# Ordering of the one-hot slot table between its two DVE uses in the chunked expert loop

A Trainium2 kernel in raw Bass, reviewed for correctness before it was run.

## The reference

~~~python
import jax, jax.numpy as jnp
from jax import lax
import numpy as np
D_MODEL = 1024
BATCH = 1
SEQ = 256
DEPTH = 1
DEC_BATCH = 8
DEC_SEQ = 4
PAST_LEN = 2048
PAGE_SIZE = 128
POOL_WINDOWS = (2, 4, 8, 16)
POOL_GROUPS = 4
POOL_GROUP_DIM = D_MODEL // 8
D_POOL = POOL_GROUPS * POOL_GROUP_DIM
POOL_BUF = 16 - 1
RET_HEADS = 4
RET_DK = D_MODEL // 8
RET_DV = D_MODEL // 4
D_RET_K = RET_HEADS * RET_DK
D_RET_V = RET_HEADS * RET_DV
RET_CHUNK = 128
ROPE_BASE = 10000.0
IN_WIDTHS = (D_POOL, D_RET_K, D_RET_K, D_RET_V, D_RET_V, D_MODEL, D_MODEL)
D_IN = D_POOL + 2 * D_RET_K + 2 * D_RET_V + 2 * D_MODEL
N_EXPERTS = 64
TOP_K = 8
N_GROUPS = 8
TOPK_GROUPS = 4
D_EXPERT = D_MODEL // 4
ROUTED_SCALE = 2.5
N_MOD = 6
EPS = 1e-6
kernel_name = "hybrid_pool_retention_moe_decode_step"
def rmsnorm(x, g):
    xf = x.astype(jnp.float32)
    y = xf * lax.rsqrt(jnp.mean(xf * xf, axis=-1, keepdims=True) + EPS)
    return (y * g.astype(jnp.float32)).astype(x.dtype)
def modulate(h, shift, scale):
    return h * (1 + scale[:, None, :]) + shift[:, None, :]
def split_columns(z):
    outs, off = [], 0
    for w in IN_WIDTHS:
        outs.append(z[..., off:off + w])
        off += w
    return outs
def rotary(x, pos):
    half = x.shape[-1] // 2
    inv = jnp.power(ROPE_BASE, -jnp.arange(half, dtype=jnp.float32) / half)
    ang = pos.astype(jnp.float32)[:, None] * inv[None, :]
    cos = jnp.cos(ang)[None, :, None, :]
    sin = jnp.sin(ang)[None, :, None, :]
    xf = x.astype(jnp.float32)
    x1, x2 = xf[..., :half], xf[..., half:]
    return jnp.concatenate([x1 * cos - x2 * sin, x1 * sin + x2 * cos], axis=-1).astype(x.dtype)
def pool_mix(u_ext, start_pos, L):
    B = u_ext.shape[0]
    uf = u_ext.astype(jnp.float32)
    cs = jnp.concatenate([jnp.zeros((B, 1, D_POOL), jnp.float32), jnp.cumsum(uf, axis=1)], axis=1)
    pos = start_pos + jnp.arange(L, dtype=jnp.int32)
    outs = []
    for gi, w in enumerate(POOL_WINDOWS):
        lo, hi = gi * POOL_GROUP_DIM, (gi + 1) * POOL_GROUP_DIM
        win = cs[:, POOL_BUF + 1:POOL_BUF + 1 + L, lo:hi] - cs[:, POOL_BUF + 1 - w:POOL_BUF + 1 - w + L, lo:hi]
        cnt = jnp.minimum(w, pos + 1).astype(jnp.float32)
        outs.append(win / cnt[None, :, None])
    mean = jnp.concatenate(outs, axis=-1)
    return (mean - uf[:, POOL_BUF:]).astype(u_ext.dtype)
def retention_scan(S0, q, k, v, log_g, chunk):
    B, L, H, _ = q.shape
    nc = L // chunk
    idx = jnp.arange(chunk, dtype=jnp.float32)
    diff = idx[:, None] - idx[None, :]
    causal = diff >= 0
    intra = jnp.where(causal[None], jnp.exp(log_g[:, None, None] * jnp.maximum(diff, 0.0)[None]), 0.0)
    q_dec = jnp.exp(log_g[None, :] * (idx[:, None] + 1.0))
    k_dec = jnp.exp(log_g[None, :] * (chunk - 1.0 - idx[:, None]))
    s_dec = jnp.exp(log_g * chunk)
    def to_chunks(t):
        return t.reshape(B, nc, chunk, *t.shape[2:]).swapaxes(0, 1)
    def step(S, qkv):
        qc, kc, vc = qkv
        qf, kf, vf = qc.astype(jnp.float32), kc.astype(jnp.float32), vc.astype(jnp.float32)
        scores = jnp.einsum('bchd,bmhd->bhcm', qf, kf) * intra[None]
        inner = jnp.einsum('bhcm,bmhe->bche', scores, vf)
        cross = jnp.einsum('bchd,bhde->bche', qf * q_dec[None, :, :, None], S)
        S_new = s_dec[None, :, None, None] * S + jnp.einsum('bchd,bche->bhde', kf * k_dec[None, :, :, None], vf)
        return S_new, inner + cross
    S_fin, o = lax.scan(step, S0, (to_chunks(q), to_chunks(k), to_chunks(v)))
    o = o.swapaxes(0, 1).reshape(B, L, H, -1)
    return o, S_fin
def token_mixer(h, pool_prefix, S0, start_pos, chunk, log_g,
                w_in, w_pool_group, pool_scale, w_branch_pool, w_branch_ret, w_out):
    B, L, _ = h.shape
    u, q, k, v, g, gate_a, gate_b = split_columns(h @ w_in)
    u_ext = jnp.concatenate([pool_prefix.astype(u.dtype), u], axis=1)
    pm = pool_mix(u_ext, start_pos, L)
    pm = jnp.einsum('blgc,gcd->blgd', pm.reshape(B, L, POOL_GROUPS, POOL_GROUP_DIM), w_pool_group)
    pm = pm.reshape(B, L, D_POOL) * pool_scale
    a = pm @ w_branch_pool
    pos = start_pos + jnp.arange(L, dtype=jnp.int32)
    qh = rotary(q.reshape(B, L, RET_HEADS, RET_DK), pos)
    kh = rotary(k.reshape(B, L, RET_HEADS, RET_DK), pos) * (RET_DK ** -0.5)
    vh = v.reshape(B, L, RET_HEADS, RET_DV)
    o, S_new = retention_scan(S0, qh, kh, vh, log_g, chunk)
    o = o * lax.rsqrt(jnp.mean(o * o, axis=-1, keepdims=True) + EPS)
    o = o.reshape(B, L, D_RET_V).astype(h.dtype)
    r = (jax.nn.silu(g) * o) @ w_branch_ret
    merged = jax.nn.sigmoid(gate_a) * a + jax.nn.sigmoid(gate_b) * r
    return merged @ w_out, u_ext[:, -POOL_BUF:], S_new
def moe(h, w_router, b_router, w_exp_gate, w_exp_up, w_exp_down, w_sh_gate, w_sh_up, w_sh_down):
    T = h.shape[0]
    s = jax.nn.sigmoid(h.astype(jnp.float32) @ w_router.astype(jnp.float32))
    sb = s + b_router.astype(jnp.float32)
    grp_score = lax.top_k(sb.reshape(T, N_GROUPS, N_EXPERTS // N_GROUPS), 2)[0].sum(-1)
    _, gidx = lax.top_k(grp_score, TOPK_GROUPS)
    gmask = jax.nn.one_hot(gidx, N_GROUPS, dtype=jnp.float32).sum(1) > 0
    emask = jnp.repeat(gmask, N_EXPERTS // N_GROUPS, axis=1)
    _, eidx = lax.top_k(jnp.where(emask, sb, -jnp.inf), TOP_K)
    sel = jnp.take_along_axis(s, eidx, axis=1)
    wts = sel / jnp.sum(sel, axis=-1, keepdims=True) * ROUTED_SCALE
    gates = jnp.einsum('tke,tk->te', jax.nn.one_hot(eidx, N_EXPERTS, dtype=jnp.float32), wts)
    def expert_step(acc, ew):
        g_e, wg, wu, wd = ew
        hid = jax.nn.silu(h @ wg) * (h @ wu)
        return acc + g_e[:, None] * (hid @ wd).astype(jnp.float32), None
    acc, _ = lax.scan(expert_step, jnp.zeros((T, D_MODEL), jnp.float32),
                      (gates.T, w_exp_gate, w_exp_up, w_exp_down))
    shared = (jax.nn.silu(h @ w_sh_gate) * (h @ w_sh_up)) @ w_sh_down
    return (acc + shared.astype(jnp.float32)).astype(h.dtype)
def setup_inputs(seed: int = 0) -> dict:
    key = jax.random.key(seed)
    ks = jax.random.split(key, 32)
    nrm = jax.random.normal
    f32 = jnp.float32
    inp = {
        "x_prompt": nrm(ks[0], (BATCH, SEQ, D_MODEL), f32),
        "x_sample": nrm(ks[1], (DEC_BATCH, DEC_SEQ, D_MODEL), f32),
        "c_prompt": nrm(ks[2], (BATCH, D_MODEL), f32),
        "c_sample": nrm(ks[3], (DEC_BATCH, D_MODEL), f32),
        "state_pool": nrm(ks[4], (DEPTH, DEC_BATCH, POOL_BUF, D_POOL), f32),
        "state_ret": 0.5 * nrm(ks[5], (DEPTH, DEC_BATCH, RET_HEADS, RET_DK, RET_DV), f32),
        "w_ada": 0.5 * D_MODEL ** -0.5 * nrm(ks[6], (DEPTH, D_MODEL, N_MOD * D_MODEL), f32),
        "b_ada": 0.01 * nrm(ks[7], (DEPTH, N_MOD * D_MODEL), f32),
        "g_norm1": 1.0 + 0.01 * nrm(ks[8], (DEPTH, D_MODEL), f32),
        "w_in": D_MODEL ** -0.5 * nrm(ks[9], (DEPTH, D_MODEL, D_IN), f32),
        "w_pool_group": POOL_GROUP_DIM ** -0.5 * nrm(ks[10], (DEPTH, POOL_GROUPS, POOL_GROUP_DIM, POOL_GROUP_DIM), f32),
        "pool_scale": 1.0 + 0.1 * nrm(ks[11], (DEPTH, D_POOL), f32),
        "w_branch_pool": D_POOL ** -0.5 * nrm(ks[12], (DEPTH, D_POOL, D_MODEL), f32),
        "w_branch_ret": D_RET_V ** -0.5 * nrm(ks[13], (DEPTH, D_RET_V, D_MODEL), f32),
        "w_out": D_MODEL ** -0.5 * nrm(ks[14], (DEPTH, D_MODEL, D_MODEL), f32),
        "g_norm2": 1.0 + 0.01 * nrm(ks[15], (DEPTH, D_MODEL), f32),
        "w_router": D_MODEL ** -0.5 * nrm(ks[16], (DEPTH, D_MODEL, N_EXPERTS), f32),
        "b_router": 0.01 * nrm(ks[17], (DEPTH, N_EXPERTS), f32),
        "w_exp_gate": D_MODEL ** -0.5 * nrm(ks[18], (DEPTH, N_EXPERTS, D_MODEL, D_EXPERT), f32),
        "w_exp_up": D_MODEL ** -0.5 * nrm(ks[19], (DEPTH, N_EXPERTS, D_MODEL, D_EXPERT), f32),
        "w_exp_down": D_EXPERT ** -0.5 * nrm(ks[20], (DEPTH, N_EXPERTS, D_EXPERT, D_MODEL), f32),
        "w_sh_gate": D_MODEL ** -0.5 * nrm(ks[21], (DEPTH, D_MODEL, D_EXPERT), f32),
        "w_sh_up": D_MODEL ** -0.5 * nrm(ks[22], (DEPTH, D_MODEL, D_EXPERT), f32),
        "w_sh_down": D_EXPERT ** -0.5 * nrm(ks[23], (DEPTH, D_EXPERT, D_MODEL), f32),
        "g_final": 1.0 + 0.01 * nrm(ks[24], (D_MODEL,), f32),
    }
    return inp
def reference(x_prompt, x_sample, c_prompt, c_sample, state_pool, state_ret,
              w_ada, b_ada, g_norm1, w_in, w_pool_group, pool_scale, w_branch_pool,
              w_branch_ret, w_out, g_norm2, w_router, b_router, w_exp_gate, w_exp_up,
              w_exp_down, w_sh_gate, w_sh_up, w_sh_down, g_final):
    B, S, D = x_prompt.shape
    DB, DS, _ = x_sample.shape
    log_g = jnp.log(1.0 - jnp.power(2.0, -5.0 - jnp.arange(RET_HEADS, dtype=jnp.float32)))
    xp, xs = x_prompt, x_sample
    pool_p, ret_p, pool_s, ret_s = [], [], [], []
    for l in range(DEPTH):
        mod_p = (c_prompt @ w_ada[l] + b_ada[l]).reshape(B, N_MOD, D)
        mod_s = (c_sample @ w_ada[l] + b_ada[l]).reshape(DB, N_MOD, D)
        mix_w = (log_g, w_in[l], w_pool_group[l], pool_scale[l], w_branch_pool[l], w_branch_ret[l], w_out[l])
        hp = modulate(rmsnorm(xp, g_norm1[l]), mod_p[:, 0], mod_p[:, 1])
        hs = modulate(rmsnorm(xs, g_norm1[l]), mod_s[:, 0], mod_s[:, 1])
        mp, bp, sp = token_mixer(hp, jnp.zeros((B, POOL_BUF, D_POOL), hp.dtype),
                                 jnp.zeros((B, RET_HEADS, RET_DK, RET_DV), jnp.float32),
                                 0, RET_CHUNK, *mix_w)
        ms, bs, ss = token_mixer(hs, state_pool[l], state_ret[l].astype(jnp.float32),
                                 PAST_LEN, DS, *mix_w)
        xp = xp + mod_p[:, 2][:, None, :] * mp
        xs = xs + mod_s[:, 2][:, None, :] * ms
        pool_p.append(bp)
        ret_p.append(sp.astype(x_prompt.dtype))
        pool_s.append(bs)
        ret_s.append(ss.astype(state_ret.dtype))
        hp2 = modulate(rmsnorm(xp, g_norm2[l]), mod_p[:, 3], mod_p[:, 4])
        hs2 = modulate(rmsnorm(xs, g_norm2[l]), mod_s[:, 3], mod_s[:, 4])
        flat = jnp.concatenate([hp2.reshape(B * S, D), hs2.reshape(DB * DS, D)], axis=0)
        f = moe(flat, w_router[l], b_router[l], w_exp_gate[l], w_exp_up[l], w_exp_down[l],
                w_sh_gate[l], w_sh_up[l], w_sh_down[l])
        xp = xp + mod_p[:, 5][:, None, :] * f[:B * S].reshape(B, S, D)
        xs = xs + mod_s[:, 5][:, None, :] * f[B * S:].reshape(DB, DS, D)
    y_prompt = rmsnorm(xp, g_final)
    y_sample = rmsnorm(xs, g_final)
    new_pool_prompt = jnp.stack(pool_p, axis=0)
    new_ret_prompt = jnp.stack(ret_p, axis=0)
    new_pool_sample = jnp.stack(pool_s, axis=0)
    new_ret_sample = jnp.stack(ret_s, axis=0)
    return (y_prompt, y_sample, new_pool_prompt, new_ret_prompt, new_pool_sample, new_ret_sample)
_drawn_inputs = setup_inputs
def setup_inputs(seed=0):
    import zlib
    import numpy as np
    out = dict(_drawn_inputs(seed))
    spreads = {}
    factors = {}
    for name, (base, spread) in spreads.items():
        noise = np.random.default_rng([zlib.crc32(name.encode()), seed]).standard_normal(out[name].shape)
        drawn = base * np.exp(spread * noise) if base else spread * noise
        out[name] = __import__('jax').numpy.asarray(drawn.astype(out[name].dtype))
    for name, factor in factors.items():
        out[name] = (out[name] * factor).astype(out[name].dtype)
    return out
~~~

## The kernel before

This version failed with a data race:

~~~text
RaceCondition: Single-core race (core 0)
WRITE(oh) without proper synchronization with prior op READ(oh) which is DVE instruction #313, but this WRITE is only synchronized with DVE instructions through #312.
Prior Instruction I-3252 : DVE TensorTensor wait:S[oh_s]>=1 out=[dt.float32@ohg_set:[[384, 128], [1, 384]]] in=[dt.float32@oh_set:[[384, 128], [1, 384]], dt.float32@gatec_set:[[312, 128], [104, 3], [1, 2], [0, 64]]] op=AluOpType.mult  update:S[ohg_s]++1
Current Instruction I-3285 : DVE TensorTensor out=[dt.float32r@oh_set:[[384, 128], [1, 384]]] in=[dt.float32@cst_set+2448:[[2566, 128], [0, 3], [0, 2], [1, 64]], dt.float32@keyc_set:R[DVE_tmp_3290][[312, 128], [104, 3], [1, 2], [0, 64]]] op=AluOpType.is_equal  update:S[oh_s]++1
~~~

Parts that the change does not touch are left out, as marked.

~~~python
from contextlib import ExitStack
import numpy as np
import concourse.bass as bass
from concourse import mybir
ALU = mybir.AluOpType
ACT = mybir.ActivationFunctionType
F32 = mybir.dt.float32
F32R = mybir.dt.float32r
I32 = mybir.dt.int32
AX_X = mybir.AxisListType.X
P = 128
D = 1024
KD = D // P
SEQ, DEC_B, DEC_L = 256, 8, 4
NS = DEC_B * DEC_L
T = SEQ + NS
TOK = [(0, P), (P, P), (SEQ, NS)]
PAST = 2048
WINDOWS = (2, 4, 8, 16)
PB = 15
G = 4
DV = 256
CHUNK = 128
NMOD = 6
NSEQ = 1 + DEC_B
E = 64
NG, EG = 8, 8
DE = 256
SCALE_OUT = 2.5
EPS = 1e-6
BC = 512
RING = 3
LOW = -1e30
C_ID, C_SWAP, C_ONES = 0, P, 2 * P
C_COS = 3 * P
C_SIN = C_COS + T
C_INTRA = C_SIN + T
C_QDEC = C_INTRA + G * P
C_INTRAS = C_QDEC + G * (CHUNK + NS)
C_ICNT = C_INTRAS + G * NS
C_KDEC = C_ICNT + G * 16
C_KDECS = C_KDEC + G
C_ROWB = C_KDECS + G
C_UP = C_ROWB + DEC_B
C_SLOT = C_UP + P
C_ENUM = C_SLOT + 64
C_OVER = C_ENUM + 1
C_FULL = C_OVER + 40
C_QUAD = C_FULL + 4
NC_COLS = C_QUAD + 9
C = 64
KEY0 = 1000.0
MAX_OVER = 36
NCH = E + 40
MIN_Q, MAX_Q = E // 4, (E + MAX_OVER) // 4
Z_U, Z_Q, Z_K, Z_G, Z_A, Z_B = 0, 4, 8, 12, 20, 28
NZ = 36
V_ADA, V_G1, V_G2, V_GF, V_PS = 0, 48, 56, 64, 72
NV = 76
# ... lines 60 to 62 left out
def shape_constants():
# ... lines 64 to 69 left out
    pos = np.concatenate([np.arange(SEQ), np.tile(PAST + np.arange(DEC_L), DEC_B)]).astype(f)
    ang = (np.concatenate([inv, inv])[:, None] * pos[None, :]).astype(f).astype(np.float64)
    c[:, C_COS:C_COS + T] = np.cos(ang)
    c[:, C_SIN:C_SIN + T] = np.sin(ang) * np.where(np.arange(P) < 64, -1.0, 1.0)[:, None]
    lg = log_decays().astype(np.float64)
    ks = P ** -0.5
    m, q = np.arange(P)[:, None], np.arange(P)[None, :]
    ms, qs = np.arange(NS)[:, None], np.arange(NS)[None, :]
    for h in range(G):
        c[:, C_INTRA + h * P:C_INTRA + (h + 1) * P] = np.where(q >= m, np.exp(lg[h] * np.maximum(q - m, 0)), 0) * ks
        c[:NS, C_INTRAS + h * NS:C_INTRAS + (h + 1) * NS] = np.where(
            (qs >= ms) & (qs // DEC_L == ms // DEC_L), np.exp(lg[h] * np.maximum(qs - ms, 0)), 0) * ks
        w = C_QDEC + h * (CHUNK + NS)
        c[:, w:w + CHUNK] = np.exp(lg[h] * (np.arange(CHUNK) + 1.0))[None, :]
        c[:, w + CHUNK:w + CHUNK + NS] = np.exp(lg[h] * (np.arange(NS) % DEC_L + 1.0))[None, :]
        c[:, C_KDEC + h] = np.exp(lg[h] * (CHUNK - 1.0 - np.arange(P))) * ks
        c[:NS, C_KDECS + h] = np.exp(lg[h] * (DEC_L - 1.0 - np.arange(NS) % DEC_L)) * ks
        c[:, C_ICNT + h * 16:C_ICNT + (h + 1) * 16] = 1.0 / np.minimum(WINDOWS[h], np.arange(16) + 1.0)[None, :]
    for b in range(DEC_B):
        c[b * DEC_L:(b + 1) * DEC_L, C_ROWB + b] = 1.0
# ... lines 90 to 101 left out
def build(nc, consts, x_prompt, x_sample, c_prompt, c_sample, state_pool, state_ret, w_ada, b_ada, g_norm1,
# ... lines 103 to 108 left out
    with ExitStack() as ctx:
        def sb(name, shape):
            return ctx.enter_context(nc.sbuf_tensor(name, shape, F32))
        def sb_r(name, shape):
            return ctx.enter_context(nc.sbuf_tensor(name, shape, F32R))
        def sem(name):
            return ctx.enter_context(nc.semaphore(name))
# ... lines 116 to 128 left out
        def mb(name, shape):
            return mixer.enter_context(nc.sbuf_tensor(name, shape, F32))
        ring = mb("ring", [P, RING, KD * BC])
        S = mb("S", [P, G, DEC_B, DV])
# ... lines 133 to 142 left out
        W_GU = KD * 2 * DE
# ... lines 144 to 168 left out
        ids = ctx.enter_context(nc.sbuf_tensor("ids", [1, NCH], I32))
        nquads = ctx.enter_context(nc.sbuf_tensor("nquads", [1, 1], I32))
# ... lines 171 to 179 left out
        LP, LS = SEQ + PB, DEC_L + PB
        PW = G * LP + G * DEC_B * LS
# ... lines 182 to 188 left out
        bank = [ctx.enter_context(nc.psum_tensor(f"bank{i}", [P, 512], F32)) for i in range(8)]
# ... lines 190 to 208 left out
        Z, Y = Tiles(), Tiles()
# ... lines 210 to 236 left out
        Z_END, Y_END = Z.n, Y.n
        mready = [sem(f"mready{i}") for i in range(8)]
        mfree = [sem(f"mfree{i}") for i in range(8)]
        M = Tiles()
# ... lines 241 to 252 left out
        M_B, M_T, M_D, M_A, M_C, M_E, M_PAIR = 0, 1, 2, 4, 6, 8, 16
# ... lines 254 to 269 left out
        S_ = {}
        for name in ("eps", "xT_sq", "h1", "rot", "qd_s", "pm", "kbl", "osq", "sig_ab", "silu_g",
                     "gated", "merged", "x1_sq", "h2", "router_set", "x2_sq", "yT", "gates_s", "yh_s", "sg_s",
                     "sel_s", "no_s", "chunks_s", "tables_s", "oh_s", "ohg_s", "zero_s", "pt_s"):
            S_[name] = sem(name)
        dve_chain = sem("dve_chain")
        N_ADA_A, N_UQK, N_V, N_FM, N_ADA_B = 4, 3, 2, 6, 8
# ... lines 277 to 324 left out
        N_FRONT_STORES = 1 + 2 + 1 + G
# ... lines 326 to 418 left out
        def _(pe):
            def done(ins, r, n):
                ins.then_inc(ready[bk(r, n)], 1)
            def out(r, n):
                return bank[bk(r, n)]
            def sums(r, n, rows, arrive=None):
                fill_wait(pe, r, n)
                for k, row in enumerate(rows):
                    if arrive is not None:
                        pe.wait_ge(arrive, k + 1)
                    last = pe.matmul(out(r, n)[:, 0:T], ones, row, start=(k == 0), stop=(k == len(rows) - 1))
# ... lines 430 to 679 left out
            with pe.Fori(0, turns) as q:
                for s in range(2):
# ... lines 682 to 700 left out
                    m_fill_wait(pe, base + M_T, more)
                    pe.wait_ge(S_["ohg_s"], q * 2 + (s + 1))
                    for t, (t0, w) in enumerate(TOK):
                        last = pe.transpose(mout(base + M_T)[:, t0:t0 + w], ohg[0:w, t, :], ident[0:w, 0:w])
# ... lines 705 to 869 left out
        def _(dve):
# ... lines 871 to 939 left out
                dve.tensor_tensor(cur[0][:, s:G, lo:LP], prev[0][:, s:G, lo:LP], prev[0][:, s:G, lo - sh:LP - sh],
                                  ALU.add)
                for g in range(s, G):
                    last = dve.tensor_tensor(cur[1][:, g, :, lo:LS], prev[1][:, g, :, lo:LS],
                                             prev[1][:, g, :, lo - sh:LS - sh], ALU.add)
                link(last)
                prev = cur
            for t in range(2):
                read_wait(dve, 0, z_tail[t])
            for g in range(G):
                sp_, ss_ = views[g % 2]
                u = zT[:, Z_U + g, :]
                link(dve.tensor_tensor(sp_[:, g, PB:PB + 16], sp_[:, g, PB:PB + 16],
                                       cst[:, C_ICNT + 16 * g:C_ICNT + 16 * (g + 1)], ALU.mult))
                dve.tensor_tensor(u[:, 0:16], sp_[:, g, PB:PB + 16], u[:, 0:16], ALU.subtract)
                dve.scalar_tensor_tensor(u[:, 16:SEQ], sp_[:, g, PB + 16:LP], 1.0 / WINDOWS[g], u[:, 16:SEQ],
                                         ALU.mult, ALU.subtract)
                us = u[:, SEQ:T].rearrange("p (b l) -> p b l", b=DEC_B)
                dve.scalar_tensor_tensor(us, ss_[:, g, :, PB:LS], 1.0 / WINDOWS[g], us, ALU.mult, ALU.subtract)\
                   .then_inc(S_["pm"], 1)
            mod_rows(y_modb, 2 * KD, 4 * KD)
            drain_wait(dve, 1, y_modb)
            dve.wait_ge(S_["pm"], G)
            for t, (t0, w) in enumerate(TOK):
                read_wait(dve, 0, z_kt[t])
                dst, dec = (ktok[:, t, :], C_KDEC) if t < 2 else (ktoks, C_KDECS)
                last = dve.tensor_tensor(dst.rearrange("p (h d) -> p h d", h=G),
                                         src(0, z_kt[t])[0:w, :].rearrange("p (h d) -> p h d", h=G),
                                         bcast(cst[0:w, dec:dec + G], 2, P), ALU.mult)
                freed(last, 0, z_kt[t])
            drain_wait(dve, 0, z_kt[2])
            for b in range(DEC_B):
                last = dve.tensor_scalar(kblk[:, b, :], ktoks, cst[0:NS, C_ROWB + b:C_ROWB + b + 1], None, ALU.mult)
            last.then_inc(S_["kbl"], 1)
            def masked(h):
                n = y_sc[h]
                read_wait(dve, 1, n)
                dve.tensor_tensor(sT[:, h % 2, 0:SEQ].rearrange("p (c q) -> p c q", c=2),
                                  src(1, n)[:, 0:SEQ].rearrange("p (c q) -> p c q", c=2),
                                  bcast(cst[:, C_INTRA + h * P:C_INTRA + (h + 1) * P], 1, 2), ALU.mult)
                freed(dve.tensor_tensor(sT[0:NS, h % 2, SEQ:T], src(1, n)[0:NS, SEQ:T],
                                        cst[0:NS, C_INTRAS + h * NS:C_INTRAS + (h + 1) * NS], ALU.mult), 1, n)
                read_wait(dve, 1, y_s0[h])
                freed(dve.tensor_copy(SP0[:, h, :], src(1, y_s0[h])[:, 0:DV]), 1, y_s0[h])
            for h in range(G + 1):
                if h < G:
                    masked(h)
                if h > 0:
                    g = h - 1
                    read_wait(dve, 1, y_s1[g])
                    drain_wait(dve, 1, y_s0[g])
                    freed(dve.scalar_tensor_tensor(SP0[:, g, :], SP0[:, g, :], s_dec[g], src(1, y_s1[g])[:, 0:DV],
                                                   ALU.mult, ALU.add), 1, y_s1[g])
                    for bp in range(DEC_B // 2):
                        n = y_ss[g][bp]
                        read_wait(dve, 1, n)
                        st = S[:, g, 2 * bp:2 * bp + 2, :].rearrange("p b e -> p (b e)")
                        freed(dve.scalar_tensor_tensor(st, st, s_dec_s[g], src(1, n)[:, :], ALU.mult, ALU.add), 1, n)
            dve.wait_ge(S_["sig_ab"], 1)
            for j in range(KD):
                read_wait(dve, 0, z_a[j])
                a = zT[:, Z_A + j, :]
                freed(dve.tensor_tensor(a, a, src(0, z_a[j])[:, 0:T], ALU.mult), 0, z_a[j])
            dve.wait_ge(S_["silu_g"], 1)
            for h in range(G):
                drain_wait(dve, 1, y_hn[h])
                u = zT[:, Z_U + h, :]
                link(dve.reciprocal(u, u))
                gg = zT[:, Z_G + 2 * h:Z_G + 2 * h + 2, :]
                link(dve.tensor_tensor(gg, gg, bcast(u, 1, 2), ALU.mult))
                for et in range(2):
                    o = zT[:, (Z_Q, Z_K)[et] + h, :]
                    g_ = zT[:, Z_G + 2 * h + et, :]
                    last = dve.tensor_tensor(g_, g_, o, ALU.mult)
                last.then_inc(S_["gated"], 1)
            for j in range(KD):
                read_wait(dve, 0, z_r[j])
                b = zT[:, Z_B + j, :]
                freed(dve.tensor_tensor(b, b, src(0, z_r[j])[:, 0:T], ALU.mult), 0, z_r[j])
                drain_wait(dve, 0, z_r[j])
                drain_wait(dve, 0, z_a[j])
                dve.tensor_tensor(zT[:, Z_A + j, :], zT[:, Z_A + j, :], b, ALU.add).then_inc(S_["merged"], 1)
            def residual(z, k, gate, last_sem):
                read_wait(dve, 0, z)
                m = src(0, z)
                tmp = zT[:, 8 + k, SEQ:T]
                dve.scalar_tensor_tensor(xT[:, k, 0:SEQ], m[:, 0:SEQ], modT[:, gate + k, 0:1], xT[:, k, 0:SEQ],
                                         ALU.mult, ALU.add)
                freed(dve.tensor_tensor(tmp.rearrange("p (b l) -> p b l", b=DEC_B),
                                        m[:, SEQ:T].rearrange("p (b l) -> p b l", b=DEC_B),
                                        bcast(modT[:, gate + k, 1:NSEQ], 2, DEC_L), ALU.mult), 0, z)
                drain_wait(dve, 0, z)
                link(dve.tensor_tensor(xT[:, k, SEQ:T], xT[:, k, SEQ:T], tmp, ALU.add))
                dve.tensor_tensor(zT[:, k, :], xT[:, k, :], xT[:, k, :], ALU.mult).then_inc(last_sem, 1)
            for k in range(KD):
                residual(z_m[k], k, 2 * KD, S_["x1_sq"])
            modulate(V_G2, 3 * KD, 4 * KD, (1, y_n2)).then_inc(S_["h2"], 1)
            dve.wait_ge(stored, 16 * N_FRONT_STORES)
            dve.memset(sc_s[:, :, :], 0.5).then_inc(S_["router_set"], 1)
            for t in range(3):
                m_drain_wait(dve, m_rt[t])
            dve.wait_ge(ld["router"], 32)
            dve.memset(gsc[:, :, 8:12], LOW)
            dve.memset(etop[:, :, :], LOW)
            link(dve.tensor_tensor(sc_b, sc_s, bcast(brow[:, :], 1, 3), ALU.add))
            for t in range(3):
                for g in range(NG):
                    last = dve.max(gtop[:, t, g, :], sc_b[:, t, g * EG:(g + 1) * EG])
            link(last)
            link(dve.tensor_tensor(gsc[:, :, 0:NG], gtop[:, :, :, 0], gtop[:, :, :, 1], ALU.add))
            for t in range(3):
                last = dve.max(gsort[:, t, :], gsc[:, t, 0:NG])
            link(last)
            link(dve.tensor_copy(etop[:, :, 0:4], gsort[:, :, 0:4]))
            for t in range(3):
                last = dve.match_replace(grep[:, t, :], etop[:, t, :], gsc[:, t, :], 2 * LOW)
            link(last)
            link(dve.tensor_scalar(gmask, grep[:, :, 0:NG], 1.5 * LOW, None, ALU.is_le))
            link(dve.tensor_scalar(gfill, gmask, 1.0, -LOW, ALU.subtract, ALU.mult))
            by_group = lambda ap: ap.rearrange("p t (g e) -> p (t g) e", g=NG)
            one = lambda ap: bcast(ap.rearrange("p t g -> p (t g)"), 2, EG)
            link(dve.tensor_tensor(by_group(sc_m), by_group(sc_b), one(gmask), ALU.mult))
            link(dve.tensor_tensor(by_group(sc_m), by_group(sc_m), one(gfill), ALU.add))
            for t in range(3):
                last = dve.max(etop[:, t, :], sc_m[:, t, :])
            link(last)
            for t in range(3):
                last = dve.match_replace(sc_r[:, t, :], etop[:, t, :], sc_m[:, t, :], 2 * LOW)
            link(last)
            dve.tensor_scalar(sel, sc_r, 1.5 * LOW, None, ALU.is_le).then_inc(S_["sel_s"], 1)
            dve.wait_ge(S_["sel_s"], 1)
            link(dve.tensor_tensor(gates, sel, sc_s, ALU.mult))
            link(dve.tensor_reduce(wsum, gates, AX_X, ALU.add))
            link(dve.reciprocal(winv, wsum))
            link(dve.tensor_scalar(winv, winv, SCALE_OUT, None, ALU.mult))
            link(dve.tensor_tensor(gates, gates, bcast(winv, 2, E), ALU.mult))
            def msrc(n):
                return bank[n % 8]
            def mfreed(ins, n):
                ins.then_inc(mfree[n % 8], 1)
            for f in range(2):
                m_drain_wait(dve, m_sgu[f])
                m_read_wait(dve, m_sgu[2 + f])
                mfreed(dve.tensor_tensor(hidS[:, f, :], sgS[:, f, :], msrc(m_sgu[2 + f])[:, 0:T], ALU.mult), m_sgu[2 + f])
            m_read_wait(dve, m_rank)
            link(dve.memset(keys, 0.0))
            for t, (t0, w) in enumerate(TOK):
                last = dve.scalar_tensor_tensor(keys[0:w, t, :], msrc(m_rank)[0:w, t * E:(t + 1) * E], KEY0, sel[0:w, t, :],
                                                ALU.add, ALU.mult)
                if t == 2:
                    mfreed(last, m_rank)
            for t, (t0, w) in enumerate(TOK):
                for c in range(2):
                    n = m_hx[2 * t + c]
                    m_read_wait(dve, n)
                    dve.wait_ge(S_["yh_s"], 2 * t + c + 1)
                    cc = slice(c * BC, (c + 1) * BC)
                    hi, lo = (xh[:, t, cc], xl[:, t, cc]) if t < 2 else (xs[0:NS, cc], xs[NS:2 * NS, cc])
                    mfreed(dve.tensor_tensor(lo, msrc(n)[0:w, :], hi.bitcast(F32), ALU.subtract), n)
            m_read_wait(dve, m_keyT)
            dve.tensor_copy(keyT[:, 0:T], msrc(m_keyT)[0:E, 0:T])
            mfreed(dve.tensor_copy(keyT[:, T:T + NS], msrc(m_keyT)[0:E, SEQ:T]), m_keyT)
            m_read_wait(dve, m_gateT)
            mfreed(dve.tensor_copy(gateT[:, :], msrc(m_gateT)[0:E, 0:T]), m_gateT)
            m_drain_wait(dve, m_keyT)
            chosen = sgE
            link(dve.tensor_scalar(chosen, keyT[:, 0:T], 0.5 * KEY0, None, ALU.is_ge))
            link(dve.tensor_reduce(e_cnt, chosen, AX_X, ALU.add))
            link(dve.tensor_scalar(e_full, cst[0:E, C_FULL:C_FULL + 4], e_cnt, None, ALU.is_lt))
            dve.tensor_reduce(e_no, e_full, AX_X, ALU.add).then_inc(S_["no_s"], 1)
            m_read_wait(dve, m_ob)
            mfreed(dve.tensor_copy(e_ob, msrc(m_ob)[0:E, 0:1]), m_ob)
            m_drain_wait(dve, m_ob)
            dve.tensor_copy(selc[:, 0:E], ident[0:E, 0:E])
            dve.memset(selb[:, 0:E], 0.0)
            over, later, right = selc[:, E:NCH], selb[:, E:NCH], oE
            dve.wait_ge(S_["no_s"], 1)
            link(dve.tensor_scalar(later, cst[0:E, C_OVER:C_OVER + 40], e_ob, None, ALU.subtract))
            link(dve.tensor_scalar(right, later, e_no, None, ALU.is_lt))
            link(dve.scalar_tensor_tensor(over, later, 0.0, right, ALU.is_ge, ALU.mult))
            link(dve.tensor_scalar(later, later, 1.0, -float(C), ALU.add, ALU.mult))
            dve.tensor_tensor(later, later, over, ALU.mult).then_inc(S_["tables_s"], 1)
            m_read_wait(dve, m_ids)
            dve.tensor_scalar(q_full, cst[0:1, C_QUAD:C_QUAD + 9], msrc(m_ids)[0:1, NCH:NCH + 1], None, ALU.is_lt)\
               .then_inc(dve_chain, 1)
            chain[0] += 1
            dve.wait_ge(dve_chain, chain[0])
            mfreed(dve.tensor_copy(ids[:, :], msrc(m_ids)[0:1, 0:NCH]), m_ids)
            link(dve.tensor_reduce(q_n, q_full, AX_X, ALU.add))
            m_drain_wait(dve, m_ids)
            dve.tensor_scalar(nquads[:, :], q_n, float(MIN_Q), None, ALU.add).then_inc(S_["chunks_s"], 1)
            dve.memset(keyc[:, :, :], 0.0)
            link(dve.memset(gatec[:, :, :], 0.0))
            for n, dst in ((m_keyc, keyc), (m_gatec, gatec)):
                m_read_wait(dve, n)
                dve.tensor_copy(dst[:, 0:2, :].rearrange("p t c -> p (t c)"), msrc(n)[:, 0:2 * NCH])
                w = 2 * NS if n == m_keyc else NS
                mfreed(dve.tensor_copy(dst[0:w, 2, :], msrc(n)[0:w, 2 * NCH:3 * NCH]), n)
            m_drain_wait(dve, m_keyc)
            m_drain_wait(dve, m_gatec)
            def slots(chunk):
                two = keyc[:, :, bass.ds(chunk, 2)]
                row = bcast(bcast(cst[:, C_SLOT:C_SLOT + C], 1, 2), 1, 3)
                dve.tensor_tensor(oh[:, :, :].rearrange("p t (j s) -> p t j s", j=2), row, bcast(two, 3, C),
                                  ALU.is_equal).then_inc(S_["oh_s"], 1)
            def gated_slots(chunk, count):
                dve.wait_ge(S_["oh_s"], count)
                two = gatec[:, :, bass.ds(chunk, 2)]
                dve.tensor_tensor(ohg[:, :, :].rearrange("p t (j s) -> p t j s", j=2),
                                  oh[:, :, :].bitcast(F32).rearrange("p t (j s) -> p t j s", j=2), bcast(two, 3, C),
                                  ALU.mult).then_inc(S_["ohg_s"], 1)
            def low_parts(n0, buf, highs, more=0):
                for c in range(2):
                    dve.wait_ge(S_["yh_s"], highs + (c + 1))
                    cc = slice(c * BC, (c + 1) * BC)
                    mfreed(dve.scalar_tensor_tensor(yl[:, cc], msrc(n0 + c)[:, :], gslot[buf][:, 0:1],
                                                    yh[:, cc].bitcast(F32), ALU.mult, ALU.subtract), n0 + c)
            def add_up(n0, more=0):
                for k in range(KD):
                    m_read_wait(dve, n0 + k, more)
                    mfreed(dve.tensor_tensor(acc[:, k, :], acc[:, k, :], msrc(n0 + k)[:, 0:T], ALU.add), n0 + k)
            slots(0)
            gated_slots(0, 1)
            for n in m_sd:
                m_drain_wait(dve, n)
            dve.memset(pt[1][:, :].bitcast(F32), 0.0)
            dve.memset(gslot[1][:, :], 0.0).then_inc(S_["pt_s"], 1)
            dve.memset(yT[:, :, :], 0.0).then_inc(S_["zero_s"], 1)
            turns = load_turns(dve)
            m_read_wait(dve, m_a0[1])
            with dve.Fori(0, turns) as q:
                for s in range(2):
                    base = m_loop + s * M_PAIR
                    more = q * 4
                    m_read_wait(dve, base + M_A + 1 - M_PAIR, more)
                    slots(q * 4 + (2 * s + 2))
                    m_read_wait(dve, base + M_B, more)
                    dve.wait_ge(S_["sg_s"], q * 2 + (s + 1))
                    mfreed(dve.tensor_tensor(hid[:, :, :].rearrange("p f s -> p (f s)"),
                                             sg[:, :, :].rearrange("p f s -> p (f s)"), msrc(base + M_B)[:, 4 * C:8 * C],
                                             ALU.mult), base + M_B)
                    m_read_wait(dve, base + M_T, more)
                    dve.tensor_reduce(gslot[s][:, :], msrc(base + M_T)[:, 0:T], AX_X, ALU.add).then_inc(S_["pt_s"], 1)
                    mfreed(dve.tensor_scalar(pt[s][:, :], msrc(base + M_T)[:, 0:T], 0.0, None, ALU.is_gt), base + M_T)
                    gated_slots(q * 4 + (2 * s + 2), q * 2 + (s + 2))
                    m_read_wait(dve, base + M_D + 1, more)
                    low_parts(base + M_D, 1 - s, q * 4 + (6 + 2 * s))
                    add_up(base + M_E, more)
            more = turns * 4
            low_parts(m_dl[0], 1, turns * 4 + 6)
            add_up(m_el[0], more)
            for k in range(KD):
                m_drain_wait(dve, m_el[k], more)
                dve.scalar_tensor_tensor(xT[:, k, 0:SEQ], acc[:, k, 0:SEQ], modT[:, 5 * KD + k, 0:1], xT[:, k, 0:SEQ],
                                         ALU.mult, ALU.add)
            fs = toks(acc[:, :, SEQ:T])
            link(dve.tensor_tensor(fs, fs, bcast(modT[:, 5 * KD:6 * KD, 1:NSEQ], 3, DEC_L), ALU.mult))
            link(dve.tensor_tensor(xT[:, :, SEQ:T], xT[:, :, SEQ:T], acc[:, :, SEQ:T], ALU.add))
            for k in range(KD):
                dve.tensor_tensor(sq2[:, k, :], xT[:, k, :], xT[:, k, :], ALU.mult).then_inc(S_["x2_sq"], 1)
            m_drain_wait(dve, m_nf, more)
            link(dve.reciprocal(rstd[:, :], rstd[:, :]))
            link(dve.tensor_tensor(hT[:, :, :], xT[:, :, :], bcast(rstd[:, :], 1, KD), ALU.mult))
            dve.tensor_tensor(hT[:, :, :], hT[:, :, :], bcast(vecT[:, V_GF:V_GF + KD], 2, T), ALU.mult)\
               .then_inc(S_["yT"], 1)
_INS = ["x_prompt", "x_sample", "c_prompt", "c_sample", "state_pool", "state_ret", "w_ada", "b_ada", "g_norm1",
        "w_in", "w_pool_group", "pool_scale", "w_branch_pool", "w_branch_ret", "w_out", "g_norm2", "w_router",
        "b_router", "w_exp_gate", "w_exp_up", "w_exp_down", "w_sh_gate", "w_sh_up", "w_sh_down", "g_final"]
_OUTS = [(1, SEQ, D), (DEC_B, DEC_L, D), (1, 1, PB, 512), (1, 1, G, P, DV), (1, DEC_B, PB, 512), (1, DEC_B, G, P, DV)]
def kernel(**inputs):
    import concourse.bacc as bacc
    from concourse.bass_utils import run_bass_kernel_spmd
    nc = bacc.Bacc("TRN2", target_bir_lowering=False, num_devices=1)
    arrays = {"consts": shape_constants()}
    args = [nc.dram_tensor("consts", arrays["consts"].shape, F32, kind="ExternalInput").ap()]
    for name in _INS:
        arrays[f"in_{name}"] = np.ascontiguousarray(inputs[name])
        args.append(nc.dram_tensor(f"in_{name}", arrays[f"in_{name}"].shape, F32, kind="ExternalInput").ap())
    for i, shape in enumerate(_OUTS):
        args.append(nc.dram_tensor(f"out_{i}", shape, F32, kind="ExternalOutput").ap())
    build(nc, *args)
    r = run_bass_kernel_spmd(nc, [arrays], core_ids=[0])
    return tuple(r.results[0][f"out_{i}"] for i in range(len(_OUTS)))
~~~

## The change

The expert loop builds a one-hot slot table `oh` for the next pair of chunks while `gated_slots` turns it into the gate-weighted table `ohg`. The change gives `slots` a second argument, a count of `ohg_s` that DVE waits for before it rewrites `oh`. The last `gated_slots` has then finished reading the table before it is overwritten. The first call has no predecessor and passes `None`.

~~~diff
--- before.py
+++ after.py
@@ -1136,9 +1136,11 @@
                 w = 2 * NS if n == m_keyc else NS
                 mfreed(dve.tensor_copy(dst[0:w, 2, :], msrc(n)[0:w, 2 * NCH:3 * NCH]), n)
             m_drain_wait(dve, m_keyc)
             m_drain_wait(dve, m_gatec)
-            def slots(chunk):
+            def slots(chunk, before):
+                if before is not None:
+                    dve.wait_ge(S_["ohg_s"], before)
                 two = keyc[:, :, bass.ds(chunk, 2)]
                 row = bcast(bcast(cst[:, C_SLOT:C_SLOT + C], 1, 2), 1, 3)
                 dve.tensor_tensor(oh[:, :, :].rearrange("p t (j s) -> p t j s", j=2), row, bcast(two, 3, C),
                                   ALU.is_equal).then_inc(S_["oh_s"], 1)
@@ -1157,9 +1159,9 @@
             def add_up(n0, more=0):
                 for k in range(KD):
                     m_read_wait(dve, n0 + k, more)
                     mfreed(dve.tensor_tensor(acc[:, k, :], acc[:, k, :], msrc(n0 + k)[:, 0:T], ALU.add), n0 + k)
-            slots(0)
+            slots(0, None)
             gated_slots(0, 1)
             for n in m_sd:
                 m_drain_wait(dve, n)
             dve.memset(pt[1][:, :].bitcast(F32), 0.0)
@@ -1171,9 +1173,9 @@
                 for s in range(2):
                     base = m_loop + s * M_PAIR
                     more = q * 4
                     m_read_wait(dve, base + M_A + 1 - M_PAIR, more)
-                    slots(q * 4 + (2 * s + 2))
+                    slots(q * 4 + (2 * s + 2), q * 2 + (s + 1))
                     m_read_wait(dve, base + M_B, more)
                     dve.wait_ge(S_["sg_s"], q * 2 + (s + 1))
                     mfreed(dve.tensor_tensor(hid[:, :, :].rearrange("p f s -> p (f s)"),
                                              sg[:, :, :].rearrange("p f s -> p (f s)"), msrc(base + M_B)[:, 4 * C:8 * C],
~~~

## The check

The check is the build for the chip, then a run in the instruction-level simulator with its race detector on. The run must end, and the outputs must be finite and agree with the reference within bounds. The ways it can end:

A. it passes
B. a data race: two accesses to the same memory (SBUF, PSUM or DRAM) that nothing orders, a PSUM bank conflict among them
C. a semaphore race: a wait that different increments can meet, or an increment or clear that is not ordered with a wait and can change what the wait sees
D. deadlock or hang: instructions wait on each other for ever, whether the build finds the cycle, the simulator stops, or the run times out
E. NaN or inf turns up in an output or on the way
F. wrong values: finite, but they differ from the reference by more than the check allows
G. a read of memory that was never written or still holds another tile's data, or an access out of bounds
H. the build refuses the kernel: no space, an operand or instruction that the hardware rules do not allow, or a check of the builder such as low-precision accumulation
I. the chip stops the program with an error

## The review, before the run

**The reported hazard.** `oh` has one writer, `slots`, and two readers: `gated_slots` on DVE and, as inferred, the PE gather into the `M_A` tiles. Number the loop steps n = 2q + s.

- Before the loop `gated_slots(0, 1)` raises `ohg_s` to 1, and each step adds one. When `slots` of step n is reached, n + 1 increments have been issued.
- The new wait is `q * 2 + (s + 1)`, which is n + 1. It can only be met once the latest reader has finished. At q=0, s=0 it asks for 1, at s=1 for 2, and at q=1, s=0 for 3.
- A smaller count would leave the race and a larger one would hang; this one is exact. It waits on an earlier DVE instruction, so it adds no cycle.
- `ohg_s` is raised only by DVE in the shown code, and PE already waits on the same count before its transposes. No foreign increment can meet the wait.

**The rest of `oh` and `ohg`.**

- `oh_s` is 1 before the loop and n + 2 after `slots` of step n. `gated_slots` asks for `q * 2 + (s + 2)`, which agrees.
- The PE gather of step n-1 is covered by `m_read_wait(dve, base + M_A + 1 - M_PAIR, more)`. Sixteen tiles per step over eight banks is four fills per bank per turn, so `more = q * 4` is consistent across the turn boundary. Trip 0 is covered by `m_read_wait(dve, m_a0[1])`.
- `ohg` is rewritten only after `m_read_wait(dve, base + M_T, more)`, which follows the PE transposes that read it.

**Other DVE buffers in the loop, which the earlier run had not passed on DVE.**

- `gslot[s]`: written at step n, last read by `low_parts` at step n-1. `add_up` of step n-1 then waits for the `M_E` tiles. Those consume `yl`, so PE must already have waited for `low_parts`. The order is transitive.
- `pt[s]`: its last PE reader is `M_E` of step n-1, and `add_up` waited for all eight banks. `pt[1]` and `gslot[1]` are zeroed for step 0.
- `acc[:, k, :]`: a same-engine read-after-write. The earlier add raises `mfree` of the bank of its `M_E` tile, PE needs that before refilling the bank, and DVE waits for the new fill. Closed.
- `hid`: the earlier write frees the bank of its `M_B` tile. PE needs that bank back before the next `M_B`, whose ready count DVE awaits.
- `yl` and `yh`: `yh_s` stands at 6 before the loop and rises by 2 a step. The wait is `q * 4 + (6 + 2 * s)` plus c + 1, and the tail asks for `turns * 4 + 6` plus c + 1. Both agree.
- `M_D` read by ACT and DVE: DVE waits for `yh_s` of the same half first, so the two do not meet on a bank. `M_B` is serialised in the same way by `sg_s`.

**Bounds.** `turns` is at most 16 + 9 = 25, so the last `slots` starts at chunk 24·4 + 4 = 100 and covers 100 and 101, inside `NCH` = 104. `keyc` and `gatec` are zeroed in full before the partial copies.

**Tail.** `m_drain_wait(dve, m_el[k], more)` orders the final `acc` reads. The two `link` calls order the squares after the `xT` updates.

**Build.** The new wait uses the same register expression as the existing `sg_s` wait, and the earlier version built and simulated into this loop.

**Numerics.** The change alters no arithmetic. The one-hot and 0/1 tables are exact, and the high/low split protects the scatter. How keys and expert inputs are rounded on PE is not fully visible.

**Least trust.** The PE, ACT and weight-DMA parts of the loop are mostly left out. The earlier run stopped at the first in-loop `slots`, so later trips of those engines are not vouched for. Two places matter most: weight-ring reuse under register-valued waits, and PE's wait on `oh_s` before the gather. A second unordered pair there is the most likely way to fail.

Chances: A 0.62, B 0.15, C 0.03, D 0.06, E 0.03, F 0.06, G 0.03, H 0.01, I 0.01.

Forecast: A

## The result

The version passed the check.

## Why

The two runs decide the main point. The versions differ only in the new wait and its arguments. Without it the race detector stopped on `oh`; with it the whole check passed.

**The pair that raced.** The reported read is a `mult` of `oh` with `gatec` at a static offset, so it is `gated_slots(0, 1)` before the loop. The in-loop calls index `gatec` through a register. The reported write is an `is_equal` on `keyc` through a register, so it is an in-loop `slots`.

DVE was known to be finished only "through #312". `gated_slots(0, 1)` had itself waited for `oh_s`, which covers the first `slots` and not its own read. Program order on one engine did not count as completion. The line above the rewrite, `m_read_wait(dve, base + M_A + 1 - M_PAIR, more)`, had not supplied it either: the detector still reported the pair with that wait in place.

**What closes it.** `dve.wait_ge(S_["ohg_s"], before)` waits on the increment attached to the reading instruction itself. Number the steps n = 2q + s.

- One increment comes before the loop and one comes per step. At `slots` of step n, n + 1 have been issued.
- The wait asks for `q * 2 + (s + 1)`, which is n + 1: 1, 2, 3, 4 over the first two trips.

**Slips that would break it (not run).**

- Asking for n is already met by the reader before last. At n = 0 it asks for 0 and the reported pair is open again.
- Asking for n + 2 hangs. The wait stands ahead of that step's `gated_slots`, and in the printed code the increment that reaches n + 2 is the one in that `gated_slots`, later on the same DVE queue. DVE would wait for an instruction behind itself.
- Using `q * 4`, the scale of the chunk index beside it, in place of `q * 2` agrees at q = 0. At q = 1 it asks for 5 when 3 have been issued, and hangs if the loop takes a second trip.

**The other direction.** `gated_slots` reads `oh` after `dve.wait_ge(S_["oh_s"], count)`. After `slots` of step n the value is n + 2, which equals the argument `q * 2 + (s + 2)`.

**The output table.** `ohg` is rewritten after `m_read_wait(dve, base + M_T, more)`. Those tiles are filled by the PE transposes that read `ohg`, so the old contents have been consumed. PE waits for `q * 2 + (s + 1)`, the same count DVE now awaits.

**Accumulator and slot buffers.** `add_up` waits for each `M_E` tile before adding. Each add frees its bank. If PE waits for that before it refills, as its printed `m_fill_wait` for `M_T` suggests (the `M_E` lines are left out), the next add to the same `acc` row follows the last one. `low_parts` reads `gslot[1 - s]` while the step writes `gslot[s]`, so the two alternate.

**Bounds.** `turns` reaches at most 16 + 9 = 25. The last `slots` reads columns 100 and 101 of 104.

**Not settled.** The PE gather, the ACT half and the weight loads are largely left out above. Their ordering rests on the pass alone. The number of trips the checked inputs took is not printed, so counts at the upper limit of `turns` are arithmetic and not run. Whether the old code was also unordered on later steps was not run, since its run ended at the first report.

## On a chip

A simulator pass does not show silicon timing or how the chip rounds the `float32r` operands, and no chip run is shown. A same-engine hazard has been measured there: the Trainium skill, page "VectorE: DVE Perf Modes", says consecutive DVE instructions with no semaphore can read stale data despite the pipeline drain. That measurement concerns a read after a write, and one intervening DVE instruction also removed it; here three memsets stand between the reported read and write. For the write after a read repaired here, the evidence is the race detector's report.

## The review in hindsight

The forecast was right. The deciding step was numbering the loop steps and comparing issued increments with the wait: "When `slots` of step n is reached, n + 1 increments have been issued", against a wait of n + 1. That settled the reported race and a hang on the new wait at once, because one less reopens the first and one more causes the second.

It also followed the other DVE buffers of the loop, which mattered because the earlier run had stopped before it could report on them. For the `acc` chain, the add, the freed bank and the next read wait are in the printed lines; PE's wait before it refills the `M_E` banks is left out and was inferred.

The doubt it kept, on weight-ring reuse and PE's wait on `oh_s`, concerned lines that are left out above. Giving B 0.15 there was a fair reading of what could be checked. No real flaw stands out.

## What to carry to other kernels

When one engine rewrites a buffer that an earlier instruction of the same engine read, look for a wait or an explicit drain that covers that read, such as a wait on the reader's own increment; in the earlier run program order did not satisfy the race detector. For a wait inside a loop, write out the increments issued at that point, prologue included, for at least two trips and compare them with the expression. If the awaited increment is on the same engine as the wait, check that it stands earlier in that queue. A first race report ends the run, so trace the remaining buffers of the loop as well before trusting a repair.
